# A change to a kernel

A Trainium2 kernel in Tile for eight cores. Each change is traced through the code before it is run; then its result is given, and at the end why.

## The inputs

From the reference program:

~~~python
D_MODEL = 1024
BATCH = 1
SEQ = 512
DEPTH = 2
DEC_BATCH = 1
DEC_SEQ = 1024
PAST_LEN = 128
GRID_W = 64
HEAD_DIM = 64
N_Q_HEADS = 8
N_KV_HEADS = 2
Q_PER_KV = N_Q_HEADS // N_KV_HEADS
ATTN_W = N_Q_HEADS * HEAD_DIM
KV_W = N_KV_HEADS * HEAD_DIM
HYENA_W = 512
HYENA_ORDER = 2
MIX_W = ATTN_W + HYENA_W
SHORT_CONV = 3
FILT_EMB = 33
FILT_BANDS = (FILT_EMB - 1) // 2
FILT_HID = 64
N_FILT = HYENA_ORDER * 2 * HYENA_W
MIN_DECAY = math.log(100.0) / 1.5
MAX_DECAY = math.log(100.0) / 0.3
MOD_SHIFT = 0.05
ROPE_THETA = 10000.0
ROPE_FREQS = HEAD_DIM // 4
Q_BLOCK = 128
EPS = 1e-6
SPLITS = (ATTN_W, ATTN_W + KV_W, ATTN_W + 2 * KV_W, 2 * ATTN_W + 2 * KV_W,
          2 * ATTN_W + 2 * KV_W + (HYENA_ORDER + 1) * HYENA_W)
D_IN_PROJ = SPLITS[-1] + HYENA_W
kernel_name = "hymba_gqa_axialrope_hyena_encoder"
_drawn_inputs = setup_float32
def setup_float32(seed: int = 0) -> dict:
    key = jax.random.key(0)
    ks = jax.random.split(key, 24)
    n = jax.random.normal
    f32 = jnp.float32
    return {
        "x_prompt": n(ks[0], (BATCH, SEQ, D_MODEL), f32),
        "x_sample": n(ks[1], (DEC_BATCH, DEC_SEQ, D_MODEL), f32),
        "norm_w": 1.0 + 0.02 * n(ks[2], (DEPTH, D_MODEL), f32),
        "w_in": n(ks[3], (DEPTH, D_MODEL, D_IN_PROJ), f32) * D_MODEL ** -0.5,
        "q_norm_w": 1.0 + 0.02 * n(ks[4], (DEPTH, HEAD_DIM), f32),
        "k_norm_w": 1.0 + 0.02 * n(ks[5], (DEPTH, HEAD_DIM), f32),
        "conv_w": n(ks[6], (DEPTH, SHORT_CONV, (HYENA_ORDER + 1) * HYENA_W), f32) * SHORT_CONV ** -0.5,
        "conv_b": 0.01 * n(ks[7], (DEPTH, (HYENA_ORDER + 1) * HYENA_W), f32),
        "filt_w1": n(ks[8], (DEPTH, FILT_EMB, FILT_HID), f32) * FILT_EMB ** -0.5,
        "filt_b1": 0.01 * n(ks[9], (DEPTH, FILT_HID), f32),
        "filt_w2": n(ks[10], (DEPTH, FILT_HID, FILT_HID), f32) * FILT_HID ** -0.5,
        "filt_b2": 0.01 * n(ks[11], (DEPTH, FILT_HID), f32),
        "filt_w3": n(ks[12], (DEPTH, FILT_HID, N_FILT), f32) * FILT_HID ** -0.5,
        "filt_freq": 1.0 + 0.1 * n(ks[13], (DEPTH, FILT_HID), f32),
        "filt_decay": jax.random.uniform(ks[14], (DEPTH, N_FILT), f32, MIN_DECAY, MAX_DECAY),
        "hyena_bias": 0.1 * n(ks[15], (DEPTH, HYENA_ORDER, HYENA_W), f32),
        "attn_out_norm_w": 1.0 + 0.02 * n(ks[16], (DEPTH, ATTN_W), f32),
        "hyena_out_norm_w": 1.0 + 0.02 * n(ks[17], (DEPTH, HYENA_W), f32),
        "w_out": n(ks[18], (DEPTH, MIX_W, D_MODEL), f32) * MIX_W ** -0.5,
        "final_norm_w": 1.0 + 0.02 * n(ks[19], (D_MODEL,), f32),
    }
def setup_float32(seed=0):
    import zlib
    import numpy as np
    out = dict(_drawn_inputs(seed))
    spreads = {}
    factors = {'q_norm_w': 5.477,
     'k_norm_w': 4.854,
     'conv_b': 3.537,
     'filt_b1': 7.192,
     'filt_b2': 6.2,
     'attn_out_norm_w': 4.718,
     'hyena_out_norm_w': 5.788,
     'final_norm_w': 2.836}
    for name, (base, spread) in spreads.items():
        noise = np.random.default_rng([zlib.crc32(name.encode()), seed]).standard_normal(out[name].shape)
        drawn = base * np.exp(spread * noise) if base else spread * noise
        out[name] = __import__('jax').numpy.asarray(drawn.astype(out[name].dtype))
    for name, factor in factors.items():
        out[name] = (out[name] * factor).astype(out[name].dtype)
    return out
def setup_inputs():
    return {k: jnp.asarray(v).astype(jnp.bfloat16) for k, v in setup_float32(0).items()}
~~~

## The kernel

This version passes the check below.

~~~python
import math
import numpy as np
import concourse.bass as bass
from concourse import mybir
F32 = mybir.dt.float32
F16 = mybir.dt.float16
BF = mybir.dt.bfloat16
ALU = mybir.AluOpType
ACT = mybir.ActivationFunctionType
AX = mybir.AxisListType
GROUPS = [list(range(8))]
MAGIC = 12582912.0
EXP_A2A = [3000]
EXP_S = [8000]
EXP_P = [5000]
PI = math.pi
def input_shard_spec():
    return {}
def _consts():
    m = np.arange(512)
    f = np.arange(512) + 0.5
    the = np.pi * np.outer(2 * m, f) / 1024.0
    tho = np.pi * np.outer(2 * m + 1, f) / 1024.0
    mats = [np.cos(the), np.sin(the), np.cos(tho), np.sin(tho)]
    fw = np.stack([x / 32.0 for x in mats])
    iv = np.stack([x.T / 32.0 for x in mats[:2]])
    pk = lambda a: np.ascontiguousarray(
        a.reshape(-1, 4, 128, 512).transpose(2, 0, 1, 3).reshape(128, -1).astype(np.float16))
    fw, iv = pk(fw), pk(iv)
    tok = np.zeros((12, 128), np.int64)
    for t in range(4):
        tok[t] = 2 * (128 * t + np.arange(128))
        tok[4 + t] = tok[t] + 1
        tok[8 + t] = 128 * t + np.arange(128)
    freqs = 10000.0 ** (-np.arange(16) / 16.0)
    row, col = tok // 64, tok % 64
    ang = np.stack([row, col], -1)[..., None] * freqs
    cos, sin = np.cos(ang), np.sin(ang)
    c64 = np.stack([cos, cos], -2).reshape(12, 128, 64)
    s64 = np.stack([sin, -sin], -2).reshape(12, 128, 64)
    rc = np.ascontiguousarray(c64.transpose(1, 0, 2).reshape(128, 768).astype(np.float16))
    rs = np.ascontiguousarray(s64.transpose(1, 0, 2).reshape(128, 768).astype(np.float16))
    zt = np.zeros((33, 12, 128))
    negt = np.zeros((128, 12))
    for T in range(12):
        L = 512 if T >= 8 else 1024
        n = tok[T]
        t = n / (L - 1.0)
        w = 2 * np.pi * n / L
        bands = np.linspace(1e-4, 15, 16)
        a = w[:, None] * bands[None]
        zt[:, T] = np.concatenate([t[:, None], np.cos(a), -np.sin(a)], -1).T
        negt[:, T] = -t
    zt = np.ascontiguousarray(zt.reshape(33, 1536).astype(np.float16))
    negt = np.ascontiguousarray(negt.astype(np.float32))
    return fw, iv, rc, rs, zt, negt
def kernel(tc, ins, outs):
    nc = tc.nc
    pid = nc.partition_id()
    fw_n, iv_n, rc_n, rs_n, zt_n, negt_n = _consts()
    fw_d = nc.inline_tensor(fw_n, name="c_fw")
    iv_d = nc.inline_tensor(iv_n, name="c_iv")
    rcs_d = nc.inline_tensor(np.concatenate([rc_n, rs_n], 1), name="c_rcs")
    zt_d = nc.inline_tensor(zt_n, name="c_zt")
    negt_d = nc.inline_tensor(negt_n, name="c_negt")
    id_d = nc.inline_tensor(np.eye(128).astype(np.float16), name="c_id")
    V, S, P, G, SY = nc.vector, nc.scalar, nc.tensor, nc.gpsimd, nc.sync
    const = tc.sbuf_pool(name="const", bufs=1)
    work = tc.sbuf_pool(name="work", bufs=2)
    work1 = tc.sbuf_pool(name="work1", bufs=1)
    psA = tc.psum_pool(name="psA", bufs=2)
    psH = tc.psum_pool(name="psH", bufs=3)
    psB = tc.psum_pool(name="psB", bufs=1)
    with const as cp, work as wp, work1 as w1p, psA as pa, psH as ph, psB as pb:
        def ct(shape, dt, name, tag=None):
            return cp.tile(shape, dt, name=name, tag=tag or name)
        def psh(name, shape=None, dt=F32):
            return ph.tile(shape or [128, 512], dt, name=name, tag="hy")
        def ps1(name, shape=None, dt=F32):
            return pb.tile(shape or [128, 512], dt, name=name, tag="one")
        def psc(name, shape=None, dt=F32):
            return pa.tile(shape or [128, 512], dt, name=name, tag="sc")
        def pstt(name, shape=None, dt=F32):
            return pa.tile(shape or [128, 512], dt, name=name, tag="st")
        xb = ct([128, 2, 1024], BF, "xb", "TEP")
        xsv = ins["x_sample"][0].rearrange("(m two) d -> two m d", two=2)
        SY.dma_start(out=xb[:, 0], in_=xsv[bass.ds(pid // 4, 1), bass.ds((pid & 3) * 128, 128), :].rearrange("o m d -> (o m) d"))
        SY.dma_start(out=xb[0:64, 1], in_=ins["x_prompt"][0][bass.ds(pid * 64, 64), :])
        def load_nw(src, dep=None):
            t = ct([128, 1024], BF, "nwb", "nwb")
            if dep is not None:
                gate(t[0:1, 0:1], dep)
            SY.dma_start(out=t[:], in_=src.partition_broadcast(128))
            return t
        xS = ct([128, 1024], F32, "xS")
        xP = ct([64, 1024], F32, "xP")
        nwb0 = load_nw(ins["norm_w"][0])
        ident = ct([128, 128], F16, "ident")
        SY.dma_start(out=ident[:], in_=id_d[:, :])
        fil = ct([128, 3, 1536], F16, "fil", "H")
        zt, h1, h2 = fil[0:33, 0], fil[:, 1], fil[:, 2]
        G.dma_start(out=zt, in_=zt_d[:, :])
        w1 = ct([33, 2, 64], BF, "w1")
        SY.dma_start(out=w1[:], in_=ins["filt_w1"].rearrange("l e h -> e l h"))
        fb = ct([128, 3], BF, "fb")
        for i, nm in enumerate(["filt_freq", "filt_b1", "filt_b2"]):
            SY.dma_start(out=fb[:, i:i + 1], in_=ins[nm][:, :].rearrange("l h -> (l h)").unsqueeze(1))
        w2 = ct([128, 128], BF, "w2")
        V.memset(w2[:], 0.0)
        w3r = ct([128, 2, 4, 64], BF, "w3r", "rvP")
        V.memset(w3r[:], 0.0)
        dec = ct([128, 2, 2, 2, 64], BF, "dec")
        for l in range(2):
            sl = slice(64 * l, 64 * l + 64)
            SY.dma_start(out=w2[sl, sl], in_=ins["filt_w2"][l])
            G.dma_start(out=w3r[sl, l], in_=ins["filt_w3"][l].rearrange("h (od c) -> h od c", od=4)[:, :, bass.ds(pid * 64, 64)])
        G.dma_start(out=dec[:].rearrange("p l o d c -> p (l o d) c"),
                    in_=ins["filt_decay"][:, :].rearrange("l (od c) -> (l od) c", od=4)[:, bass.ds(pid * 64, 64)].partition_broadcast(128))
        negt = ct([128, 12], F32, "negt")
        G.dma_start(out=negt[:], in_=negt_d[:, :])
        c0 = pid * 64
        cw = ct([128, 2, 2, 3], BF, "cw")
        V.memset(cw[:], 0.0)
        cb = ct([128, 2, 4, 64], BF, "cb")
        V.memset(cb[:], 0.0)
        ow = ct([128, 2], BF, "ow")
        for kk, (ps, ci) in enumerate([(slice(0, 64), 0), (slice(64, 128), 0), (slice(0, 64), 1)]):
            SY.dma_start(out=cw[ps, ci].rearrange("p l j -> p (l j)"), in_=ins["conv_w"].rearrange("l j (k c) -> k c (l j)", k=3)[kk, bass.ds(c0, 64)])
        qkw = ct([128, 2, 2, 64], BF, "qkw")
        SY.dma_start(out=qkw[:, 0], in_=ins["q_norm_w"][:, :].partition_broadcast(128))
        SY.dma_start(out=qkw[:, 1], in_=ins["k_norm_w"][:, :].partition_broadcast(128))
        for l in range(2):
            SY.dma_start(out=cb[:, l, 0:3, :], in_=ins["conv_b"][l].rearrange("(k c) -> k c", k=3)[:, bass.ds(c0, 64)].partition_broadcast(128))
        SY.dma_start(out=ow[0:64, :], in_=ins["attn_out_norm_w"].rearrange("l c -> c l")[bass.ds(c0, 64)])
        SY.dma_start(out=ow[64:128, :], in_=ins["hyena_out_norm_w"].rearrange("l c -> c l")[bass.ds(c0, 64)])
        hb = ct([128, 2, 2, 64], BF, "hb")
        SY.dma_start(out=hb[0:1].rearrange("p l o c -> p (l o) c"), in_=ins["hyena_bias"].rearrange("l o c -> (l o) c")[:, bass.ds(pid * 64, 64)].unsqueeze(0))
        def load_w(l, dep=None):
            wtok = ct([128, 8, 4, 64], BF, "wtok")
            wt = ct([128, 8, 4, 64], BF, "wt")
            W = ins["w_in"][l].rearrange("(k p) c -> p k c", p=128)
            kv = (pid // 4) * 64
            for i, off in enumerate([1280 + c0, 1792 + c0, 2304 + c0, 2816 + c0]):
                SY.dma_start(out=wt[:, :, i, :], in_=W[:, :, bass.ds(off, 64)])
            for i, off in enumerate([c0, 512 + kv, 640 + kv, 768 + c0]):
                SY.dma_start(out=wtok[:, :, i, :], in_=W[:, :, bass.ds(off, 64)])
            return wt, wtok
        wts = load_w(0)
        rcs = ct([128, 2, 12, 64], F16, "rcs")
        SY.dma_start(out=rcs[:], in_=rcs_d[:, :].rearrange("p (i t d) -> p i t d", i=2, t=12))
        def gate(ap, dep):
            G.tensor_copy(out=ap, in_=dep)
        def load_wo(l):
            wo = ct([128, 8, 1024], BF, "wo", "wo")
            if l == 1:
                gate(wo[0:1, 0, 0:1], hP[0:1, 0, 0, 0:1])
                gate(wo[64:65, 0, 0:1], hP[64:65, 0, 0, 0:1])
            SY.dma_start(out=wo[0:64], in_=ins["w_out"][l][0:512, :].rearrange("(r p) n -> p r n", p=64))
            SY.dma_start(out=wo[64:128], in_=ins["w_out"][l][512:1024, :].rearrange("(r p) n -> p r n", p=64))
            return wo
        mhalf = ct([128, 32], F32, "mhalf")
        V.memset(mhalf[:], -0.5)
        ones = ct([128, 128], F32, "ones")
        V.memset(ones[:], 1.0)
        one16 = ct([128, 1], F16, "one16")
        V.memset(one16[:], 1.0)
        def rsqrt(out, in_, n, scale, eps, shape2):
            tmp = wp.tile([128, n], F32, name="rs_tmp", tag=f"rst{n}")
            t = tmp[0:shape2]
            V.tensor_scalar(out=t, in0=in_, scalar1=scale, scalar2=eps, op0=ALU.mult, op1=ALU.add)
            G.tensor_tensor(out=out, in0=t, in1=mhalf[0:shape2, 0:n], op=ALU.pow)
        qs = ct([128, 2, 2, 64], F32, "qs")
        V.tensor_copy(out=qs[:, 1], in_=qkw[:, 1])
        V.tensor_scalar(out=qs[:, 0], in0=qkw[:, 0], scalar1=0.125, scalar2=None, op0=ALU.mult)
        def rope_consts(l):
            RA = ct([128, 12, 2, 64], F16, "RA")
            RB = ct([128, 12, 2, 64], F16, "RB")
            for i in range(2):
                for src, dst in ((0, RA), (1, RB)):
                    G.tensor_tensor(out=dst[:, :, i, :], in0=rcs[:, src], in1=qs[:, i, l:l + 1].to_broadcast([128, 12, 64]), op=ALU.mult)
            return RA, RB
        def diag_consts(l):
            diag = ct([128, 2, 3, 128], BF, "diag")
            for c in range(2):
                for j in range(3):
                    V.tensor_scalar(out=diag[:, c, j, :], in0=ident[:], scalar1=cwf[:, c, l, j:j + 1], scalar2=None, op0=ALU.mult)
            return diag
        hS = ct([128, 8, 8, 128], F16, "hS", "hS")
        hP = ct([128, 8, 8, 64], F16, "hP")
        def bcast2(pairs, expect=None, **kw):
            with tc.collective(replica_groups=GROUPS, shared_outs=[o for o, _ in pairs], sems=len(pairs)) as cc:
                incs = []
                for (o, i), sem in zip(pairs, cc.sems):
                    incs.append(cc.remote_dma_broadcast_einops(o, i, remote_sem=sem, **kw))
                for i, ((o, _), sem, inc) in enumerate(zip(pairs, cc.sems, incs)):
                    cc.wait_inc(sem, inc, acquire=[o], expected_ns=expect[i] if expect else None)
        def norm_to(x, n, wb, name, odt):
            junk = w1p.tile([128, 1024], F16, name="nj", tag="zz" if n == 128 else "zzp")
            ss = wp.tile([128, 1], F32, name="nss", tag=f"nss{n}")
            S.activation(out=junk[0:n], in_=x, func=ACT.Square, accum_out=ss[0:n])
            r = wp.tile([128, 1], F32, name="nr", tag=f"nr{n}")
            rsqrt(r[0:n], ss[0:n], 1, 1.0 / 1024, 1e-6, n)
            h = wp.tile([128, 1024], odt, name=name, tag="hrow")
            V.scalar_tensor_tensor(out=h[0:n], in0=x, scalar=r[0:n], in1=wb[0:n], op0=ALU.mult, op1=ALU.mult)
            return h
        def my_h(x, n, nw):
            my = ct([128, 8, n], F16, f"my{n}", "sndS" if n == 128 else "sndP")
            h = norm_to(x, n, nw, "hs", F16)
            pt = psh("ptr", [128, 1024], F16)
            for k in range(8):
                P.transpose(pt[:, n * k:n * k + n], h[0:n, 128 * k:128 * k + 128], ident[0:n, 0:n])
            (V.tensor_copy if n == 128 else S.copy)(out=my[:].rearrange("p k t -> p (k t)"), in_=pt[:, 0:8 * n])
            return my
        def ag_pair(h, my):
            return h[:].rearrange("p r k t -> p r (k t)"), my[:].rearrange("p k t -> p (k t)")
        AGP = dict(repeat="R p f -> S p R f")
        A2AP = dict(rearrange="R p S f -> S p R f", expect=EXP_A2A)
        fbf = ct([128, 3], F32, "fbf")
        frq = ct([128, 3], F32, "frq")
        flip = [0]
        pair = [("zz", "zq"), ("t1", "t2")]
        def fil_tmp(i):
            if i == 0:
                flip[0] ^= 1
            return w1p.tile([128, 512], F32, name="sa" if i == 0 else "sm", tag=pair[flip[0]][i])[:]
        def f_mm(i):
            c = i % 3
            cs = slice(512 * c, 512 * c + 512)
            p = psc("f12")
            if i < 3:
                P.matmul(p[:], lhsT=w1[:].rearrange("e l h -> e (l h)"), rhs=zt[:, cs], start=True, stop=True)
            else:
                P.matmul(p[:], lhsT=w2[:], rhs=h1[:, cs], start=True, stop=True)
            a = fil_tmp(0)
            S.activation(out=a, in_=p[:], func=ACT.Identity, scale=frq[:, 0:1], bias=frq[:, 1:2] if i < 3 else frq[:, 2:3])
            return a
        def f_sin(i, a):
            m = fil_tmp(1)
            V.tensor_scalar(out=m, in0=a, scalar1=MAGIC, scalar2=MAGIC, op0=ALU.add, op1=ALU.subtract)
            V.tensor_tensor(out=a, in0=a, in1=m, op=ALU.subtract)
            c = i % 3
            S.activation(out=(h1 if i < 3 else h2)[:, 512 * c:512 * c + 512], in_=a, func=ACT.Sin, scale=2 * PI * (1.0 - 4e-7))
        def norm_a(x, n):
            junk = w1p.tile([128, 1024], F16, name="nj", tag="sq" if n == 128 else "zzp")
            ss = wp.tile([128, 1], F32, name="nss", tag=f"nss{n}")
            S.activation(out=junk[0:n], in_=x, func=ACT.Square, accum_out=ss[0:n])
            r = wp.tile([128, 1], F32, name="nr", tag=f"nr{n}")
            rsqrt(r[0:n], ss[0:n], 1, 1.0 / 1024, 1e-6, n)
            return r
        def norm_b(x, n, wb, r):
            h = wp.tile([128, 1024], F16, name="hs", tag="hrow")
            V.scalar_tensor_tensor(out=h[0:n], in0=x, scalar=r[0:n], in1=wb[0:n], op0=ALU.mult, op1=ALU.mult)
            pt = psh("ptr", [128, 1024], F16)
            for k in range(8):
                P.transpose(pt[:, n * k:n * k + n], h[0:n, 128 * k:128 * k + 128], ident[0:n, 0:n])
            my = ct([128, 8, n], F16, f"my{n}", "sndS" if n == 128 else "sndP")
            V.tensor_copy(out=my[:].rearrange("p k t -> p (k t)"), in_=pt[:, 0:8 * n])
            return my
        ET = mybir.EngineType
        with tc.manual_schedule(engines={ET.PE, ET.DVE, ET.Activation}):
            V.tensor_copy(out=xS[:], in_=xb[:, 0])
            V.tensor_copy(out=xP[:], in_=xb[0:64, 1])
            r0 = norm_a(xb[:, 0], 128)
            r1 = norm_a(xb[0:64, 1], 64)
            V.tensor_scalar(out=fbf[:], in0=fb[:], scalar1=1.0, scalar2=None, op0=ALU.mult)
            V.tensor_scalar(out=frq[:, 0:1], in0=fbf[:, 0:1], scalar1=1.0 / (2 * PI), scalar2=None, op0=ALU.mult)
            V.tensor_scalar(out=frq[:, 1:3], in0=fbf[:, 1:3], scalar1=frq[:, 0:1], scalar2=None, op0=ALU.mult)
            a0 = f_mm(0)
            my0 = norm_b(xb[:, 0], 128, nwb0, r0)
            f_sin(0, a0)
            my1 = norm_b(xb[0:64, 1], 64, nwb0, r1)
            a1 = f_mm(1)
            f_sin(1, a1)
            for i in range(2, 6):
                a1 = f_mm(i)
                f_sin(i, a1)
        bcast2([ag_pair(hS, my0), ag_pair(hP, my1)], expect=[8000, 11000], **AGP)
        ropes = rope_consts(0)
        negt2 = ct([128, 12], F32, "negt2")
        V.scalar_tensor_tensor(out=negt2[:], in0=h2[:, 1535:1536].to_broadcast([128, 12]), scalar=0.0, in1=negt[:], op0=ALU.mult, op1=ALU.add)
        decf = w1p.tile([128, 2, 2, 2, 64], F32, name="decf", tag="fob")
        w3 = ct([128, 2, 2, 2, 64], BF, "w3")
        for l in range(2):
            V.tensor_copy(out=w3[:, l], in_=w3r[:, l].rearrange("p (o d) c -> p d o c", o=2))
            S.activation(out=decf[:, l], in_=dec[:, l].rearrange("p o d c -> p d o c"), func=ACT.Abs)
        hw = ct([128, 12, 2, 2, 128], F16, "hw", "wo")
        hwf = hw[:].rearrange("p t l d c -> p t (l d c)")
        abt = ct([128, 12, 2, 2, 128], F16, "abt", "lc")
        for T in [8, 9, 10, 11, 0, 1, 2, 3, 4, 5, 6, 7]:
            p = psc("f3")
            P.matmul(p[:], lhsT=h2[:, 128 * T:128 * T + 128], rhs=w3[:].rearrange("p l d o c -> p (l d o c)"), start=True, stop=True)
            e = w1p.tile([128, 512], F32, name="fe", tag="t1" if T % 2 else "t2")
            S.activation(out=e[:], in_=decf[:].rearrange("p l d o c -> p (l d o c)"), func=ACT.Exp, scale=negt2[:, T:T + 1])
            V.scalar_tensor_tensor(out=hwf[:, T], in0=e[:], scalar=0.05, in1=p[:], op0=ALU.add, op1=ALU.mult)
            if T in (0, 8):
                V.memset(hw[0:1, T, :, 1, :], 0.0)
            av = abt[:, T].rearrange("p l d c -> p (l d c)")
            if T % 2:
                S.activation(out=av, in_=hwf[:, T], func=ACT.Abs)
            else:
                V.scalar_tensor_tensor(out=av, in0=hwf[:, T], scalar=-1.0, in1=hwf[:, T], op0=ALU.mult, op1=ALU.max)
        fw = ct([128, 4, 4, 512], F16, "fw", "fw")
        iv = ct([128, 2, 4, 512], F16, "iv")
        fwv = fw_d[:, :].rearrange("p (a t f) -> p a t f", a=4, t=4)
        ivv = iv_d[:, :].rearrange("p (a t f) -> p a t f", a=2, t=4)
        gate(fw[0:1, 0, 0, 0:1], hP[0:1, 0, 0, 0:1])
        gate(fw[0:1, 2, 0, 0:1], hP[0:1, 0, 0, 0:1])
        gate(iv[0:1, 0, 0, 0:1], hP[0:1, 0, 0, 0:1])
        SY.dma_start(out=fw[:, 0:2], in_=fwv[:, 0:2])
        SY.dma_start(out=fw[:, 2:4], in_=fwv[:, 2:4])
        SY.dma_start(out=iv[:], in_=ivv)
        cwf = ct([128, 2, 2, 3], F32, "cwf")
        V.tensor_copy(out=cwf[:], in_=cw[:])
        owf = ct([128, 2], F32, "owf")
        G.tensor_scalar(out=owf[:], in0=ow[:], scalar1=0.5, scalar2=None, op0=ALU.mult)
        V.memset(cwf[64:128, 1, :, 1:2], 1.0)
        diag = diag_consts(0)
        H = None
        def filters2():
            sm = ps1("abs", [128, 4])
            for i, Ts in enumerate((range(8), range(8, 12))):
                for l in range(2):
                    n = 0
                    for T in Ts:
                        for d in range(2):
                            P.matmul(sm[:, 2 * i + l:2 * i + l + 1], lhsT=abt[:, T, l, d], rhs=one16[:], start=n == 0, stop=n == 2 * len(Ts) - 1)
                            n += 1
            rn = ct([128, 4], F32, "rn")
            V.reciprocal(out=rn[:], in_=sm[:])
            for i in range(2):
                V.tensor_scalar(out=rn[:, 2 * i:2 * i + 2], in0=rn[:, 2 * i:2 * i + 2], scalar1=32.0 * (1 + i), scalar2=None, op0=ALU.mult)
            dg = w1p.tile([128, 4, 128], F32, name="rdg", tag="zq")
            for i in range(4):
                V.tensor_scalar(out=dg[:, i], in0=ident[:], scalar1=rn[:, i:i + 1], scalar2=None, op0=ALU.mult)
            bc = ps1("rnb")
            P.matmul(bc[:], lhsT=ones[:], rhs=dg[:].rearrange("p a c -> p (a c)"), start=True, stop=True)
            rns = w1p.tile([128, 2, 256], F16, name="rns", tag="zz")
            S.copy(out=rns[:].rearrange("p a c -> p (a c)"), in_=bc[:])
            sd = ct([128, 2, 12, 256], F16, "sd", "lc")
            for T in range(12):
                i = 1 if T >= 8 else 0
                slot = 2 * T if T < 4 else (4 + T if T < 8 else 2 * (T - 8) + 1)
                t1 = wp.tile([128, 2, 2, 128], F16, name="sdt", tag="sdt")
                eng = V
                eng.tensor_tensor(out=t1[:, 0], in0=hw[:, T, :, 0], in1=hw[:, T, :, 1], op=ALU.add)
                eng.tensor_tensor(out=t1[:, 1], in0=hw[:, T, :, 0], in1=hw[:, T, :, 1], op=ALU.subtract)
                eng.tensor_tensor(out=sd[:, :, slot], in0=t1[:].rearrange("p s a c -> p s (a c)"),
                                  in1=rns[:, i:i + 1].to_broadcast([128, 2, 256]), op=ALU.mult)
                if T in (0, 8):
                    V.scalar_tensor_tensor(out=sd[0:1, 0, slot], in0=hb[0:1].rearrange("p l o c -> p (l o c)"), scalar=32.0 * (1 + i),
                                           in1=sd[0:1, 0, slot], op0=ALU.mult, op1=ALU.add)
            return sd
        def filters3(sd):
            nonlocal H
            H = ct([128, 2, 2, 2, 3, 4, 64], F16, "H", "H")
            for ft in range(4):
                fs = slice(128 * ft, 128 * ft + 128)
                oo = psh("Ho")
                for cs in range(2):
                    for t in range(4):
                        P.matmul(oo[:, 256 * cs:256 * cs + 256], lhsT=fw[:, 2 + cs, t, fs], rhs=sd[:, cs, 8 + t, :],
                                 start=t == 0, stop=t == 3)
                ob = w1p.tile([128, 512], F32, name="hob", tag="fob")
                S.copy(out=ob[:], in_=oo[:])
                for cs in range(2):
                    ep = psh("He")
                    for t in range(4):
                        P.matmul(ep[:], lhsT=fw[:, cs, t, fs], rhs=sd[:, cs, 2 * t:2 * t + 2, :].rearrange("p a f -> p (a f)"),
                                 start=t == 0, stop=t == 3)
                    e4 = ep[:].rearrange("p (s lo c) -> p s lo c", s=2, lo=4)
                    o4 = ob[:, 256 * cs:256 * cs + 256].rearrange("p (lo c) -> p lo c", lo=4)
                    Hv = H[:].rearrange("p l o s q t c -> p (l o) s q t c")
                    V.tensor_tensor(out=Hv[:, :, cs, 0, ft], in0=e4[:, 0], in1=o4, op=ALU.add)
                    V.tensor_tensor(out=Hv[:, :, cs, 1, ft], in0=e4[:, 0], in1=o4, op=ALU.subtract)
                    S.copy(out=Hv[:, :, cs, 2, ft], in_=e4[:, 1])
        va = ct([128, 12, 65], F16, "va")
        V.memset(va[:, :, 64:65], 1.0)
        sga = ct([128, 12, 64], F16, "sga")
        ssqk = ct([128, 12, 2], F32, "ssqk")
        rqk = ct([128, 12, 2], F32, "rqk")
        qT = ct([65, 1536], F16, "qT", "qT")
        kT = ct([65, 1536], F16, "kT", "kT")
        V.memset(kT[64:65, :], 1.0)
        class Seq:
            pass
        sS, sP = Seq(), Seq()
        for q, nm, nt, n, T0, x in ((sS, "S", 8, 128, 0, xS), (sP, "P", 4, 64, 8, xP)):
            q.nm, q.nt, q.n, q.T0, q.x, q.g = nm, nt, n, T0, x, nt // 4
            q.T = ct([128, nt, 4, 64], F16, "T" + nm, "TEP" if nt == 8 else "TP")
            q.stat = ct([128, nt, 2], F32, "stat" + nm)
            q.rv = ct([128, 8, n + 8], F16, "rv" + nm)
            q.z = ct([128, nt, 64], F16, "z" + nm)
            q.uw = 1028 if nt == 8 else 514
        def hmov(b, k, hP2):
            if b < 2:
                return hS[:, 4 * b:4 * b + 4, k, :]
            return hP2[:, k].rearrange("p r t -> p (r t)")
        def hstat(T, k, hP2):
            if T < 8:
                return hS[:, T, k, :]
            t = T - 8
            return hP2[:, k, 2 * t:2 * t + 2, :].rearrange("p r t -> p (r t)")
        def longconv(q, u, l, o):
            g, nm = q.g, q.nm
            W = 256 * g
            lc = ct([128, 8 * W], F16, "lc" + nm, "lc" if g == 2 else "lcP")
            o0 = 0
            def part(cnt):
                nonlocal o0
                r = lc[:, o0:o0 + cnt]
                o0 += cnt
                return r
            U = part(2 * W).rearrange("p (s f) -> p s f", s=2)
            T1 = part(2 * W).rearrange("p (s f) -> p s f", s=2)
            T2 = part(2 * W).rearrange("p (s f) -> p s f", s=2)
            Y = part(2 * W).rearrange("p (s f) -> p s f", s=2)
            e = psh("ec")
            for cs in range(2):
                for ft in range(4):
                    for t in range(4):
                        P.matmul(e[:, 256 * cs + 64 * ft:256 * cs + 64 * ft + 64], lhsT=fw[:, cs, t, 128 * ft:128 * ft + 128], rhs=u[t],
                                 start=t == 0, stop=t == 3)
            if g == 2:
                oo = psh("oo")
                for cs in range(2):
                    for ft in range(4):
                        for t in range(4):
                            P.matmul(oo[:, 256 * cs + 64 * ft:256 * cs + 64 * ft + 64], lhsT=fw[:, 2 + cs, t, 128 * ft:128 * ft + 128],
                                     rhs=u[4 + t], start=t == 0, stop=t == 3)
                ob = w1p.tile([128, 512], F32, name="fob", tag="fob")
                S.copy(out=ob[:], in_=oo[:])
                ev = e[:].rearrange("p (s f) -> p s f", s=2)
                ov_ = ob[:].rearrange("p (s f) -> p s f", s=2)
                V.tensor_tensor(out=U[:, :, 0:256], in0=ev, in1=ov_, op=ALU.add)
                V.tensor_tensor(out=U[:, :, 256:512], in0=ev, in1=ov_, op=ALU.subtract)
                Hf = H[:, l, o, :, 0:2].rearrange("p s q t c -> p s (q t c)")
            else:
                S.copy(out=U.rearrange("p s f -> p (s f)"), in_=e[:])
                Hf = H[:, l, o, :, 2].rearrange("p s t c -> p s (t c)")
            V.tensor_tensor(out=T1, in0=U, in1=Hf[:, 0:1].to_broadcast([128, 2, W]), op=ALU.mult)
            V.tensor_tensor(out=T2, in0=U, in1=Hf[:, 1:2].to_broadcast([128, 2, W]), op=ALU.mult)
            V.tensor_tensor(out=Y[:, 0], in0=T1[:, 0], in1=T2[:, 1], op=ALU.subtract)
            V.tensor_tensor(out=Y[:, 1], in0=T2[:, 0], in1=T1[:, 1], op=ALU.add)
            y = psh("y")
            if g == 2:
                VD = T1
                V.tensor_tensor(out=VD[:, :, 0:256], in0=Y[:, :, 0:256], in1=Y[:, :, 256:512], op=ALU.add)
                V.tensor_tensor(out=VD[:, :, 256:512], in0=Y[:, :, 0:256], in1=Y[:, :, 256:512], op=ALU.subtract)
            else:
                VD = Y
            for h in range(g):
                for t in range(4):
                    ns = slice(128 * t, 128 * t + 128)
                    for i in range(8):
                        cs, ft = i // 4, i % 4
                        st = iv[:, cs, ft, ns] if h == 0 else fw[:, 2 + cs, ft, ns]
                        P.matmul(y[:, 256 * h + 64 * t:256 * h + 64 * t + 64], lhsT=st,
                                 rhs=VD[:, cs, 256 * h + 64 * ft:256 * h + 64 * ft + 64], start=i == 0, stop=i == 7)
            return y[:, 0:W].rearrange("p (t c) -> p t c", c=64)
        def smax(q0, kc, nk):
            nm2 = wp.tile([128, 4, 2], F32, name="nm2", tag="nm2")
            nc_ = nk // 4
            for i in range(4):
                for c in range(nc_):
                    p = psc("sc")
                    P.matmul(p[:], lhsT=qT[0:64, q0 + 128 * i:q0 + 128 * i + 128],
                             rhs=kT[0:64, 128 * kc + 512 * c:128 * kc + 512 * c + 512], start=True, stop=True)
                    V.tensor_reduce(out=nm2[:, i, c:c + 1], in_=p[:], axis=AX.X, op=ALU.max)
            nm = wp.tile([128, 4], F16, name="nm", tag="nm")
            V.tensor_reduce(out=nm[:].unsqueeze(2), in_=nm2[:, :, 0:nc_], axis=AX.X, op=ALU.max, negate=True)
            pr = ps1("nmr")
            for i in range(4):
                P.matmul(pr[64:65, 128 * i:128 * i + 128], lhsT=nm[:, i:i + 1], rhs=ident[:], start=True, stop=True)
            S.copy(out=qT[64:65, q0:q0 + 512], in_=pr[64:65, :])
        def sexp(q0, kc, nk, q, zt_):
            pt = wp.tile([128, 8, 512], F16, name="pt", tag="pt")
            for kk in range(nk):
                p = pstt("st")
                kt = kc + kk
                P.matmul(p[:], lhsT=kT[:, 128 * kt:128 * kt + 128], rhs=qT[:, q0:q0 + 512], start=True, stop=True)
                S.activation(out=pt[:, kk], in_=p[:], func=ACT.Exp)
            po = ps1("pv", [128, 4, 65])
            for i in range(4):
                for kk in range(nk):
                    P.matmul(po[:, i], lhsT=pt[:, kk, 128 * i:128 * i + 128], rhs=va[:, kc + kk], start=kk == 0, stop=kk == nk - 1)
            T0 = q0 // 128
            Z0 = T0 - q.T0
            rec = wp.tile([128, 4], F32, name="rec", tag="rec")
            V.reciprocal(out=rec[:].unsqueeze(2), in_=po[:, :, 64:65])
            at = wp.tile([128, 4, 64], F32, name="at", tag="at")
            V.tensor_tensor(out=at[:], in0=po[:, :, 0:64], in1=rec[:].unsqueeze(2).to_broadcast([128, 4, 64]), op=ALU.mult)
            G.tensor_tensor(out=zt_[:, Z0:Z0 + 4, 0:64], in0=at[:], in1=sga[:, T0:T0 + 4], op=ALU.mult)
            sq = wp.tile([128, 4, 64], F32, name="asq", tag="asq")
            G.tensor_tensor(out=sq[:], in0=at[:], in1=at[:], op=ALU.mult)
            V.tensor_reduce(out=q.stat[:, Z0:Z0 + 4, 0:1], in_=sq[:], axis=AX.X, op=ALU.add)
        def tproj(q, wt, hP2):
            uT = ct([128, 2, q.uw], F16, "u" + q.nm)
            for pos in ((512, 513) if q.g == 2 else (0, 513)):
                V.memset(uT[:, :, pos:pos + 1], 0.0)
            for b, col in (((0, 0), (1, 514)) if q.g == 2 else ((2, 1),)):
                for c in range(2):
                    p = psh("pT")
                    for k in range(8):
                        P.matmul(p[:], lhsT=wt[:, k, 2 * c:2 * c + 2, :].rearrange("p a c -> p (a c)"), rhs=hmov(b, k, hP2),
                                 start=k == 0, stop=k == 7)
                    S.copy(out=uT[:, c, col:col + 512], in_=p[:])
            return uT
        def tokproj(T0, wtok, hP2, RA, RB):
            n4 = slice(T0, T0 + 4)
            t1 = w1p.tile([128, 4, 128], F32, name="t1", tag="t1")
            t2 = w1p.tile([128, 4, 128], F32, name="t2", tag="t2")
            sq = w1p.tile([128, 4, 2, 64], F32, name="sq", tag="sq")
            for j in (0, 2):
                T = T0 + j
                n2 = slice(T, T + 2)
                p = pstt("pq")
                for i in range(2):
                    for k in range(8):
                        P.matmul(p[:, 256 * i:256 * i + 256], lhsT=hstat(T + i, k, hP2), rhs=wtok[:, k].rearrange("p a c -> p (a c)"),
                                 start=k == 0, stop=k == 7)
                p3 = p[:].rearrange("p (s f) -> p s f", s=2)
                S.activation(out=sq[:, j:j + 2].rearrange("p a b c -> p a (b c)"), in_=p3[:, :, 0:128], func=ACT.Square)
                V.tensor_tensor(out=t1[:, j:j + 2], in0=p3[:, :, 0:128], in1=RA[:, n2].rearrange("p t i d -> p t (i d)"), op=ALU.mult)
                V.tensor_tensor(out=t2[:, j:j + 2], in0=p3[:, :, 0:128], in1=RB[:, n2].rearrange("p t i d -> p t (i d)"), op=ALU.mult)
                S.copy(out=va[:, n2, 0:64], in_=p3[:, :, 128:192])
                th = wp.tile([128, 2, 64], F32, name="th", tag="th")
                S.activation(out=th[:], in_=p3[:, :, 192:256], func=ACT.Tanh, scale=0.5)
                V.scalar_tensor_tensor(out=sga[:, n2], in0=th[:], scalar=1.0, in1=p3[:, :, 192:256], op0=ALU.add, op1=ALU.mult)
            V.tensor_reduce(out=ssqk[:, n4].unsqueeze(3), in_=sq[:], axis=AX.X, op=ALU.add)
            rsqrt(rqk[:, n4].rearrange("p t i -> p (t i)"), ssqk[:, n4].rearrange("p t i -> p (t i)"), 8, 1.0 / 64, 1e-6, 128)
            a = t1[:].rearrange("p t (g h f) -> p (t g) h f", g=4, h=2)
            b = t2[:].rearrange("p t (g h f) -> p (t g) h f", g=4, h=2)
            for hh in range(2):
                V.tensor_tensor(out=a[:, :, hh], in0=a[:, :, hh], in1=b[:, :, 1 - hh], op=ALU.add)
            qn = wp.tile([128, 4, 128], F16, name="qn", tag="qn")
            V.tensor_tensor(out=qn[:].rearrange("p t (i d) -> p (t i) d", i=2), in0=t1[:].rearrange("p t (i d) -> p (t i) d", i=2),
                            in1=rqk[:, n4].rearrange("p t i -> p (t i)").unsqueeze(2).to_broadcast([128, 8, 64]), op=ALU.mult)
            pt = ps1("ptq", [64, 2, 512], F16)
            for i in range(4):
                for w in range(2):
                    P.transpose(pt[:, w, 128 * i:128 * i + 128], qn[:, i, 64 * w:64 * w + 64], ident[:])
            S.copy(out=qT[0:64, 128 * T0:128 * T0 + 512], in_=pt[:, 0])
            V.tensor_copy(out=kT[0:64, 128 * T0:128 * T0 + 512], in_=pt[:, 1])
        def shortconv(q, uT, l):
            for T in range(0, q.nt, 2):
                p = psh("dg")
                for i in range(2):
                    base = 128 * ((T + i) % 4)
                    offs = (0, 1, 2) if q.g == 1 else ((513, 0, 514) if T < 4 else (0, 514, 1))
                    for c in range(2):
                        for j in range(3):
                            P.matmul(p[:, 256 * i + 128 * c:256 * i + 128 * c + 128], lhsT=uT[:, c, offs[j] + base:offs[j] + base + 128],
                                     rhs=diag[:, c, j, :], start=j == 0, stop=j == 2)
                V.tensor_tensor(out=q.T[:, T:T + 2].rearrange("p t k c -> p t (k c)"), in0=p[:].rearrange("p (s f) -> p s f", s=2),
                                in1=cb[:, l].rearrange("p k c -> p (k c)").unsqueeze(1).to_broadcast([128, 2, 256]), op=ALU.add)
        def conv1(q, l):
            y = longconv(q, [q.T[:, t, 0] for t in range(q.nt)], l, 0)
            V.tensor_tensor(out=q.z[:], in0=y, in1=q.T[:, :, 1], op=ALU.mult)
        def conv2(q, l, zt_):
            nt = q.nt
            tg = "" if q.g == 2 else "p"
            sg = wp.tile([128, nt, 64], F16, name="sg", tag="sg" + q.nm)
            S.activation(out=sg[:], in_=q.T[:, :, 3], func=ACT.Tanh, scale=0.5)
            V.scalar_tensor_tensor(out=sg[:], in0=sg[:], scalar=1.0, in1=q.T[:, :, 3], op0=ALU.add, op1=ALU.mult)
            y = longconv(q, [q.z[:, t] for t in range(nt)], l, 1)
            zz = w1p.tile([128, nt, 64], F32, name="zz", tag="zz" + tg)
            V.tensor_tensor(out=zz[:], in0=y, in1=q.T[:, :, 2], op=ALU.mult)
            zq = w1p.tile([128, nt, 64], F32, name="zq", tag="zq" + tg)
            S.activation(out=zq[:], in_=zz[:], func=ACT.Square)
            G.tensor_tensor(out=zt_[:, :, 64:128], in0=zz[:], in1=sg[:], op=ALU.mult)
            V.tensor_reduce(out=q.stat[:, :, 1:2], in_=zq[:], axis=AX.X, op=ALU.add)
        def exchange(q, l, zt_):
            n = q.n
            pa_ = ct([128, 8, n + 8], F16, "pa" + q.nm, "snd" + q.nm)
            pt = psh("ptz", [128, 1024], F16)
            for T in range(q.nt):
                P.transpose(pt[:, 128 * T:128 * T + 128], zt_[:, T], ident[:])
            V.tensor_scalar(out=pa_[:, :, 0:n], in0=pt[:, 0:8 * n].rearrange("p (r t) -> p r t", r=8), scalar1=owf[:, l:l + 1], scalar2=None, op0=ALU.mult)
            G.memset(pa_[:, :, n + 4:n + 8], 0.0)
            pst = pa_[:, :, n:n + 4].bitcast(F32)
            if n == 128:
                V.tensor_copy(out=pst, in_=q.stat[:])
            else:
                G.memset(pa_[64:128, :, n:n + 4], 0.0)
                pst = pst.rearrange("p (t u) s -> p t u s", u=2)
                V.tensor_copy(out=pst[0:64, :, 0], in_=q.stat[0:64])
                V.tensor_copy(out=pst[0:64, :, 1], in_=q.stat[64:128])
            bcast2([(q.rv[:].bitcast(F32), pa_[:].bitcast(F32))], **A2AP)
        def outproj(q, wo):
            n, rv, x = q.n, q.rv, q.x
            st = wp.tile([128, 2], F32, name="st", tag=f"st{n}")
            V.tensor_reduce(out=st[0:n].unsqueeze(2), in_=rv[0:n, :, n:n + 4].bitcast(F32).rearrange("p r s -> p s r"), axis=AX.X, op=ALU.add)
            rr = wp.tile([128, 2], F32, name="rr", tag=f"rr{n}")
            rsqrt(rr[0:n], st[0:n], 2, 1.0 / 512, 1e-6, n)
            for hf in range(2):
                hs = slice(512 * hf, 512 * hf + 512)
                A, B = psc("oA"), pstt("oB")
                for R in range(8):
                    P.matmul(A[0:n], lhsT=rv[0:64, R, 0:n], rhs=wo[0:64, R, hs], start=R == 0, stop=R == 7)
                    P.matmul(B[0:n], lhsT=rv[64:128, R, 0:n], rhs=wo[64:128, R, hs], start=R == 0, stop=R == 7)
                V.scalar_tensor_tensor(out=x[0:n, hs], in0=A[0:n], scalar=rr[0:n, 0:1], in1=x[0:n, hs], op0=ALU.mult, op1=ALU.add)
                V.scalar_tensor_tensor(out=x[0:n, hs], in0=B[0:n], scalar=rr[0:n, 1:2], in1=x[0:n, hs], op0=ALU.mult, op1=ALU.add)
        sd = filters2()
        for l in range(2):
            RA, RB = ropes
            wt, wtok = wts
            uS = tproj(sS, wt, None)
            zS = ct([128, 8, 128], F16, "ztS")
            zP = ct([128, 4, 128], F16, "ztP")
            shortconv(sS, uS, l)
            if l == 0:
                filters3(sd)
            tokproj(0, wtok, None, RA, RB)
            tokproj(4, wtok, None, RA, RB)
            conv1(sS, l)
            hP2 = wp.tile([128, 8, 8, 64], F16, name="hP2", tag="pt")
            V.tensor_copy(out=hP2[:].rearrange("p k r t -> p r k t"), in_=hP[:])
            uP = tproj(sP, wt, hP2)
            tokproj(8, wtok, hP2, RA, RB)
            if l == 0:
                wts = load_w(1)
                nwb1 = load_nw(ins["norm_w"][1])
            wo = load_wo(l)
            smax(0, 0, 8)
            smax(512, 0, 8)
            sexp(0, 0, 8, sS, zS)
            conv2(sS, l, zS)
            sexp(512, 0, 8, sS, zS)
            shortconv(sP, uP, l)
            conv1(sP, l)
            if l == 0:
                ropes = rope_consts(1)
                diag = diag_consts(1)
            exchange(sS, l, zS)
            smax(1024, 8, 4)
            conv2(sP, l, zP)
            outproj(sS, wo)
            if l == 0:
                bcast2([ag_pair(hS, my_h(xS[:], 128, nwb1))], expect=EXP_S, **AGP)
            else:
                fnw = load_nw(ins["final_norm_w"][:])
                oS = ct([128, 8, 1024], BF, "oS", "hS")
                fS = norm_to(xS[:], 128, fnw, "fs", BF)
                bcast2([(oS[:], fS[:])], expect=EXP_S, **AGP)
                ov = outs[1][0].rearrange("(r m two) d -> two m r d", two=2, r=4)
                for par in range(2):
                    SY.dma_start(out=ov[par], in_=oS[:, 4 * par:4 * par + 4])
            sexp(1024, 8, 4, sP, zP)
            exchange(sP, l, zP)
            outproj(sP, wo)
            if l == 0:
                bcast2([ag_pair(hP, my_h(xP[:], 64, nwb1))], expect=EXP_P, **AGP)
        oP = ct([64, 8, 1024], BF, "oP", "fw")
        fP = norm_to(xP[:], 64, fnw, "fp", BF)
        bcast2([(oP[:], fP[0:64])], **AGP)
        SY.dma_start(out=outs[0][0].rearrange("(r p) d -> p r d", p=64), in_=oP[:])
~~~

## The check

Each version is built for the chip and then run in the instruction-level simulator with its race detector on. The run must end, and the outputs must be finite and agree with the reference within bounds. A version can fail by a data race, a semaphore race, a deadlock, NaN or inf, wrong values, a read of memory that it has not written, or a refusal by the build. The simulator fills memory that was never written with NaN and refuses most reads of bytes that still belong to an earlier tile. Tile gives a tile its slot at its first write; tiles of one tag take their slots in the order in which the code first writes them, while other ready work may be reordered; a deadlock over slots is found when the kernel is built.

## Change 1, to the kernel above

~~~diff
--- before.py
+++ after.py
@@ -10,7 +10,6 @@
 AX = mybir.AxisListType
 GROUPS = [list(range(8))]
 MAGIC = 12582912.0
-EXP_A2A = [3000]
 EXP_S = [8000]
 EXP_P = [5000]
 PI = math.pi
@@ -135,6 +134,8 @@
         SY.dma_start(out=ow[64:128, :], in_=ins["hyena_out_norm_w"].rearrange("l c -> c l")[bass.ds(c0, 64)])
         hb = ct([128, 2, 2, 64], BF, "hb")
         SY.dma_start(out=hb[0:1].rearrange("p l o c -> p (l o) c"), in_=ins["hyena_bias"].rearrange("l o c -> (l o) c")[:, bass.ds(pid * 64, 64)].unsqueeze(0))
+        def gate(ap, dep):
+            G.tensor_copy(out=ap, in_=dep)
         def load_w(l, dep=None):
             wtok = ct([128, 8, 4, 64], BF, "wtok")
             wt = ct([128, 8, 4, 64], BF, "wt")
@@ -143,13 +144,10 @@
             for i, off in enumerate([1280 + c0, 1792 + c0, 2304 + c0, 2816 + c0]):
                 SY.dma_start(out=wt[:, :, i, :], in_=W[:, :, bass.ds(off, 64)])
             for i, off in enumerate([c0, 512 + kv, 640 + kv, 768 + c0]):
+                if dep is not None:
+                    gate(wtok[0:1, 0, i, 0:1], dep)
                 SY.dma_start(out=wtok[:, :, i, :], in_=W[:, :, bass.ds(off, 64)])
             return wt, wtok
-        wts = load_w(0)
-        rcs = ct([128, 2, 12, 64], F16, "rcs")
-        SY.dma_start(out=rcs[:], in_=rcs_d[:, :].rearrange("p (i t d) -> p i t d", i=2, t=12))
-        def gate(ap, dep):
-            G.tensor_copy(out=ap, in_=dep)
         def load_wo(l):
             wo = ct([128, 8, 1024], BF, "wo", "wo")
             if l == 1:
@@ -170,8 +168,6 @@
             V.tensor_scalar(out=t, in0=in_, scalar1=scale, scalar2=eps, op0=ALU.mult, op1=ALU.add)
             G.tensor_tensor(out=out, in0=t, in1=mhalf[0:shape2, 0:n], op=ALU.pow)
         qs = ct([128, 2, 2, 64], F32, "qs")
-        V.tensor_copy(out=qs[:, 1], in_=qkw[:, 1])
-        V.tensor_scalar(out=qs[:, 0], in0=qkw[:, 0], scalar1=0.125, scalar2=None, op0=ALU.mult)
         def rope_consts(l):
             RA = ct([128, 12, 2, 64], F16, "RA")
             RB = ct([128, 12, 2, 64], F16, "RB")
@@ -214,14 +210,18 @@
         def ag_pair(h, my):
             return h[:].rearrange("p r k t -> p r (k t)"), my[:].rearrange("p k t -> p (k t)")
         AGP = dict(repeat="R p f -> S p R f")
-        A2AP = dict(rearrange="R p S f -> S p R f", expect=EXP_A2A)
+        A2AP = dict(rearrange="R p S f -> S p R f")
         fbf = ct([128, 3], F32, "fbf")
         frq = ct([128, 3], F32, "frq")
+        negt2 = ct([128, 12], F32, "negt2")
+        decf = w1p.tile([128, 2, 2, 2, 64], F32, name="decf", tag="fob")
+        cwf = ct([128, 2, 2, 3], F32, "cwf")
+        owf = ct([128, 2], F32, "owf")
         flip = [0]
-        pair = [("zz", "zq"), ("t1", "t2")]
+        pair = [("zz", "zq"), ("t1", "t2"), ("zzp", "sq")]
         def fil_tmp(i):
             if i == 0:
-                flip[0] ^= 1
+                flip[0] = (flip[0] + 1) % 3
             return w1p.tile([128, 512], F32, name="sa" if i == 0 else "sm", tag=pair[flip[0]][i])[:]
         def f_mm(i):
             c = i % 3
@@ -241,7 +241,7 @@
             c = i % 3
             S.activation(out=(h1 if i < 3 else h2)[:, 512 * c:512 * c + 512], in_=a, func=ACT.Sin, scale=2 * PI * (1.0 - 4e-7))
         def norm_a(x, n):
-            junk = w1p.tile([128, 1024], F16, name="nj", tag="sq" if n == 128 else "zzp")
+            junk = w1p.tile([128, 1024], F16, name="nj", tag="zq" if n == 128 else "t2")
             ss = wp.tile([128, 1], F32, name="nss", tag=f"nss{n}")
             S.activation(out=junk[0:n], in_=x, func=ACT.Square, accum_out=ss[0:n])
             r = wp.tile([128, 1], F32, name="nr", tag=f"nr{n}")
@@ -257,6 +257,7 @@
             V.tensor_copy(out=my[:].rearrange("p k t -> p (k t)"), in_=pt[:, 0:8 * n])
             return my
         ET = mybir.EngineType
+        wts = load_w(0, hS[0:1, 0, 0, 0:1])
         with tc.manual_schedule(engines={ET.PE, ET.DVE, ET.Activation}):
             V.tensor_copy(out=xS[:], in_=xb[:, 0])
             V.tensor_copy(out=xP[:], in_=xb[0:64, 1])
@@ -266,23 +267,36 @@
             V.tensor_scalar(out=frq[:, 0:1], in0=fbf[:, 0:1], scalar1=1.0 / (2 * PI), scalar2=None, op0=ALU.mult)
             V.tensor_scalar(out=frq[:, 1:3], in0=fbf[:, 1:3], scalar1=frq[:, 0:1], scalar2=None, op0=ALU.mult)
             a0 = f_mm(0)
+            a1 = f_mm(1)
             my0 = norm_b(xb[:, 0], 128, nwb0, r0)
             f_sin(0, a0)
+            a2 = f_mm(2)
             my1 = norm_b(xb[0:64, 1], 64, nwb0, r1)
-            a1 = f_mm(1)
             f_sin(1, a1)
-            for i in range(2, 6):
-                a1 = f_mm(i)
-                f_sin(i, a1)
+            a3 = f_mm(3)
+            f_sin(2, a2)
+            a4 = f_mm(4)
+            f_sin(3, a3)
+            a5 = f_mm(5)
+            f_sin(4, a4)
+            w3 = ct([128, 2, 2, 2, 64], BF, "w3")
+            for l in range(2):
+                V.tensor_copy(out=w3[:, l], in_=w3r[:, l].rearrange("p (o d) c -> p d o c", o=2))
+            f_sin(5, a5)
+            V.scalar_tensor_tensor(out=negt2[:], in0=h2[:, 1535:1536].to_broadcast([128, 12]), scalar=0.0, in1=negt[:], op0=ALU.mult, op1=ALU.add)
+            for l in range(2):
+                S.activation(out=decf[:, l], in_=dec[:, l].rearrange("p o d c -> p d o c"), func=ACT.Abs)
+            V.tensor_copy(out=qs[:, 1], in_=qkw[:, 1])
+            V.tensor_scalar(out=qs[:, 0], in0=qkw[:, 0], scalar1=0.125, scalar2=None, op0=ALU.mult)
+            V.tensor_copy(out=cwf[:], in_=cw[:])
+            V.memset(cwf[64:128, 1, :, 1:2], 1.0)
+            V.tensor_scalar(out=owf[:], in0=ow[:], scalar1=0.5, scalar2=None, op0=ALU.mult)
+            diag = diag_consts(0)
         bcast2([ag_pair(hS, my0), ag_pair(hP, my1)], expect=[8000, 11000], **AGP)
+        rcs = ct([128, 2, 12, 64], F16, "rcs")
+        gate(rcs[0:1, 0, 0, 0:1], hS[0:1, 0, 0, 0:1])
+        SY.dma_start(out=rcs[:], in_=rcs_d[:, :].rearrange("p (i t d) -> p i t d", i=2, t=12))
         ropes = rope_consts(0)
-        negt2 = ct([128, 12], F32, "negt2")
-        V.scalar_tensor_tensor(out=negt2[:], in0=h2[:, 1535:1536].to_broadcast([128, 12]), scalar=0.0, in1=negt[:], op0=ALU.mult, op1=ALU.add)
-        decf = w1p.tile([128, 2, 2, 2, 64], F32, name="decf", tag="fob")
-        w3 = ct([128, 2, 2, 2, 64], BF, "w3")
-        for l in range(2):
-            V.tensor_copy(out=w3[:, l], in_=w3r[:, l].rearrange("p (o d) c -> p d o c", o=2))
-            S.activation(out=decf[:, l], in_=dec[:, l].rearrange("p o d c -> p d o c"), func=ACT.Abs)
         hw = ct([128, 12, 2, 2, 128], F16, "hw", "wo")
         hwf = hw[:].rearrange("p t l d c -> p t (l d c)")
         abt = ct([128, 12, 2, 2, 128], F16, "abt", "lc")
@@ -309,12 +323,6 @@
         SY.dma_start(out=fw[:, 0:2], in_=fwv[:, 0:2])
         SY.dma_start(out=fw[:, 2:4], in_=fwv[:, 2:4])
         SY.dma_start(out=iv[:], in_=ivv)
-        cwf = ct([128, 2, 2, 3], F32, "cwf")
-        V.tensor_copy(out=cwf[:], in_=cw[:])
-        owf = ct([128, 2], F32, "owf")
-        G.tensor_scalar(out=owf[:], in0=ow[:], scalar1=0.5, scalar2=None, op0=ALU.mult)
-        V.memset(cwf[64:128, 1, :, 1:2], 1.0)
-        diag = diag_consts(0)
         H = None
         def filters2():
             sm = ps1("abs", [128, 4])
@@ -569,7 +577,7 @@
             S.activation(out=zq[:], in_=zz[:], func=ACT.Square)
             G.tensor_tensor(out=zt_[:, :, 64:128], in0=zz[:], in1=sg[:], op=ALU.mult)
             V.tensor_reduce(out=q.stat[:, :, 1:2], in_=zq[:], axis=AX.X, op=ALU.add)
-        def exchange(q, l, zt_):
+        def exchange(q, l, zt_, expect):
             n = q.n
             pa_ = ct([128, 8, n + 8], F16, "pa" + q.nm, "snd" + q.nm)
             pt = psh("ptz", [128, 1024], F16)
@@ -585,7 +593,7 @@
                 pst = pst.rearrange("p (t u) s -> p t u s", u=2)
                 V.tensor_copy(out=pst[0:64, :, 0], in_=q.stat[0:64])
                 V.tensor_copy(out=pst[0:64, :, 1], in_=q.stat[64:128])
-            bcast2([(q.rv[:].bitcast(F32), pa_[:].bitcast(F32))], **A2AP)
+            bcast2([(q.rv[:].bitcast(F32), pa_[:].bitcast(F32))], expect=[expect], **A2AP)
         def outproj(q, wo):
             n, rv, x = q.n, q.rv, q.x
             st = wp.tile([128, 2], F32, name="st", tag=f"st{n}")
@@ -631,7 +639,7 @@
             if l == 0:
                 ropes = rope_consts(1)
                 diag = diag_consts(1)
-            exchange(sS, l, zS)
+            exchange(sS, l, zS, 3500)
             smax(1024, 8, 4)
             conv2(sP, l, zP)
             outproj(sS, wo)
@@ -646,7 +654,7 @@
                 for par in range(2):
                     SY.dma_start(out=ov[par], in_=oS[:, 4 * par:4 * par + 4])
             sexp(1024, 8, 4, sP, zP)
-            exchange(sP, l, zP)
+            exchange(sP, l, zP, 9500)
             outproj(sP, wo)
             if l == 0:
                 bcast2([ag_pair(hP, my_h(xP[:], 64, nwb1))], expect=EXP_P, **AGP)
~~~

### Trace

1. The hunks in order:
- `EXP_A2A` is removed; expectations become arguments of `exchange`.
- `gate` moves above `load_w`. `load_w` gains one gate per `wtok` slice (`wtok[0:1, 0, i, 0:1]`). The early `wts = load_w(0)` and the `rcs` load leave.
- The two `qs` writes move into the manual block.
- `A2AP` loses `expect`. `negt2`, `decf` (tag "fob"), `cwf` and `owf` are created earlier. `pair` gets a third entry ("zzp", "sq") and `flip` counts modulo 3.
- `norm_a` junk changes tag from "sq"/"zzp" to "zq"/"t2".
- `wts = load_w(0, hS[0:1, 0, 0, 0:1])` is placed before the manual block.
- The block is software-pipelined over six filter pieces and takes in `w3`, `negt2`, `decf`, `qs`, `cwf`, `owf` and `diag`.
- `rcs` is loaded after `bcast2`, behind a gate on `hS`. The old copies are deleted.
- `exchange` takes `expect`: 3500 for S, 9500 for P.

2. Expectations. Does `bcast2(..., expect=[expect], **A2AP)` pass a keyword twice? `A2AP` is now `dict(rearrange="R p S f -> S p R f")`, so `expect` arrives once. There is one pair, and `expect[0]` is read once. Both calls of `exchange` supply the new argument. No use of `EXP_A2A` remains.

3. The rotation of temporaries. `flip` starts at 0 and advances only in `fil_tmp(0)`.
- `f_mm(0)`: flip 1, a0 in "t1". `f_mm(1)`: flip 2, a1 in "zzp".
- `f_sin(0)`: m in "sq". `f_mm(2)`: flip 0, a2 in "zz".
- `f_sin(1)`: m in "zq". `f_mm(3)`: flip 1, a3 in "t1"; a0's last reader, the Sin of piece 0, is earlier.
- `f_sin(2)`: m in "t2". `f_mm(4)`: a4 in "zzp"; a1's last reader is in `f_sin(1)`, earlier.
- `f_sin(3)`: m in "sq". `f_mm(5)`: a5 in "zz"; a2 ended in `f_sin(2)`.
- `f_sin(4)` and `f_sin(5)`: m in "zq" twice, the first finished by its subtract before the second is written.

No live tile is overwritten and no later write waits on a reader placed after it. The junk tiles in "zq" and "t2" are written in `norm_a`, before any m in those tags, and have no later reader.

4. PSUM and data order in the pipeline. `psc` has two slots of tag "sc". Each `f_mm` matmul is followed at once by the Identity activation that reads its bank, so the third tile finds a freed slot. `f_mm(3)` reads `h1[:, 0:512]`, written by `f_sin(0)`. `f_mm(4)` follows `f_sin(1)` and `f_mm(5)` follows `f_sin(2)`. The matmuls therefore read written columns.

5. Moved constants. `negt2` reads `h2[:, 1535:1536]`, written by `f_sin(5)` on the line before. `cwf` is copied from `cw` and its pass-through tap is set to 1 before `diag_consts(0)` reads it. `owf` moves from GpSimd to the Vector engine with fp32 output and a bf16 SBUF input, which is legal. `qs` is written in the block before `rope_consts(0)`. `decf` stays live in "fob" until the exponentials; the next "fob" tile is `hob`, in `filters3`, after them. `w3` is copied from `w3r`, loaded earlier. These all close.

6. `rcs`. Its gate reads `hS[0:1, 0, 0, 0:1]` after `bcast2([ag_pair(hS, my0), ...])`, whose `cc.wait_inc(sem, inc, acquire=[o], ...)` acquires `hS`. The gate writes one element of `rcs`, and the DMA then overwrites the whole tile, ordered as write after write. `rope_consts(0)` reads it afterwards. Sound.

7. The new `load_w` call. For i = 0 the lines are `gate(wtok[0:1, 0, i, 0:1], dep)` and then the DMA into `wtok[:, :, 0, :]`; likewise for i = 1, 2 and 3. The copy is `G.tensor_copy(out=ap, in_=dep)`, fp16 to bf16, SBUF to SBUF on partition 0, so the operands are legal. The gated element is inside the slice that the DMA overwrites, so the copied value itself never reaches the projections.

8. Who has written `dep`, that is `hS[0:1, 0, 0, 0:1]`, by that point? `hS = ct([128, 8, 8, 128], F16, "hS", "hS")` only declares the tile. The functions between it and the call are definitions, and none has run. No memset, copy or DMA names `hS`. The first write is `bcast2([ag_pair(hS, my0), ag_pair(hP, my1)], ...)`, which stands after the whole manual block, while `load_w(0, hS[...])` stands before the block.

9. Could tracing turn this into a wait for the broadcast? Dependencies come from the access history as instructions are recorded. When the four gates are recorded, `hS` has no writer, so no read-after-write edge can exist. The later collective instead gets a write-after-read edge against the gates. The intended delay is reversed: the gates are ordered before the data, and four times over.

10. Does anything else fill that address? Tag "hS" has `bufs=1`, and its only other tile is `oS` in layer 1, far later. The slot is given at first write, and the first write has not occurred when the gate needs an address. Either the read is refused for lacking a written tile, or it reads bytes that nobody wrote, which the simulator holds as NaN. Both are a read of unwritten memory. That the copied value would be overwritten by the DMA does not remove the read itself.

11. Comparison with the existing gates. In `load_wo`, `gate(wo[0:1, 0, 0:1], hP[0:1, 0, 0, 0:1])` runs at l = 1, after `hP` was received. The `fw` and `iv` gates on `hP` come after the first `bcast2`. Each of them names bytes already written at its place in program order; only the new `load_w` call does not.

12. A hang as an alternative. The gates wait on nothing produced by the collective, since no edge from it to them exists, so there is no evident cycle through GpSimd. A build-time slot cycle would need the builder to schedule a read of an unwritten tile; the printed lines do not show how it treats one.

13. Weighing. Pipelining, tag rotation, moved constants and expectations all hold. One fault is certain on every schedule: four GpSimd copies read `hS` before its first writer in the program. It is met at the start, before any output exists. The forecast is a read of never-written memory; a build refusal over the unplaced tile is the lesser alternative.

Verdict before the run: it reads memory that it has not written, or goes out of bounds (chance of passing: 5 in 100).

### Result

The version read memory that it had not written, or went out of bounds.

~~~text
concourse.bass_interp.WorkerFailure: Worker process crashed during simulation: 1 (exit code 1), 2 (exit code 1), 4 (exit code 1), 5 (exit code 1), 6 (exit code 1), 7 (exit code 1), 8 (exit code 1)
Worker 1 raised RuntimeError: Attempt to read data for sbuf tensor hS_172 (id: 27) accessed memory that's uninitialized
(The other workers' errors are in this exception's `raised`, and on stderr.)
~~~

## Trying a fix

Step 8 found this fault: worker 1's `hS_172` is the `hS` read by the four `wtok` gates of `load_w(0, hS[0:1, 0, 0, 0:1])`, before its first writer. The repair must record the call after the first `bcast2`, whose `acquire=[o]` makes the gates wait for `hS`.

~~~diff
--- before.py
+++ after.py
@@ -258,5 +258,4 @@
             return my
         ET = mybir.EngineType
-        wts = load_w(0, hS[0:1, 0, 0, 0:1])
         with tc.manual_schedule(engines={ET.PE, ET.DVE, ET.Activation}):
             V.tensor_copy(out=xS[:], in_=xb[:, 0])
@@ -294,4 +293,5 @@
             diag = diag_consts(0)
         bcast2([ag_pair(hS, my0), ag_pair(hP, my1)], expect=[8000, 11000], **AGP)
+        wts = load_w(0, hS[0:1, 0, 0, 0:1])
         rcs = ct([128, 2, 12, 64], F16, "rcs")
         gate(rcs[0:1, 0, 0, 0:1], hS[0:1, 0, 0, 0:1])
~~~

The gates then read an acquired `hS`, as the `rcs` gate beside them does, and each `wtok` load follows its gate as write after write. The first reader, `tproj`, stands later, and no tile is added. The four `wt` loads move too but stay ungated. The remaining risk is a second fault in the pipelined block, hidden by the early stop; its tag and PSUM orders hold on recount. Chance of passing: 88 in 100.

The patched version passed the check.

The run confirms that the moved call removes the uninitialized read and that nothing it hid fails the check; the patched version was not run on a chip. The patch cures the fault. It gives up the early place of the four ungated `wt` loads, now recorded after the manual block. Splitting `load_w`, with the `wt` part left before the block and the `wtok` part after `bcast2`, would keep it.

## Why change 1 failed

`cc.wait_inc` makes this core's later accesses of the buffers in `acquire=` wait for the count. An access recorded earlier gets no wait for the data. The rule is a settled fact of the tools, and the run bears it out. Before the change these lines were protected because `load_w(0)` stood early without a gate and read nothing from `hS`.

On a chip the stray value would land in `wtok`, and the following DMA overwrites that element, ordered as write after write; the code shows no wrong result from the value itself. The chip side is not run.

The trace in hindsight. Step 8 decided it: no writer of `hS` precedes the call. Step 9 adds that the gates cannot turn into a wait for the broadcast.

The result settles the doubt left open in steps 10 and 12: the builder accepted the read of an unwritten tile, and the simulator refused it as uninitialized. There was neither a build refusal nor a slot cycle. The pass of the patched version agrees with steps 2 to 6, which found the rest of the change sound.

To carry over. When a dummy read is added to delay a load until a collective has delivered, check that the call stands after the collective in program order. An access recorded before the buffer's first writer gets no wait for the data and reads unwritten bytes or bytes that still belong to an earlier tile.
